# A change to a kernel

A Trainium2 kernel in Tile. Each change is traced through the code before it is run; then its result is given, and at the end why.

## The inputs

From the reference program:

~~~python
D_MODEL = 1024
BATCH = 1
SEQ = 512
DEPTH = 1
MIX_WIDTH = D_MODEL
RET_HEADS = 4
RET_DK = MIX_WIDTH // (2 * RET_HEADS)
RET_DV = MIX_WIDTH // (2 * RET_HEADS)
RET_WIDTH = RET_HEADS * RET_DV
RET_CHUNK = 128
DIFF_HEADS = 4
DIFF_DQK = MIX_WIDTH // (4 * DIFF_HEADS)
DIFF_DV = 2 * DIFF_DQK
DIFF_WIDTH = DIFF_HEADS * DIFF_DV
Q_BLOCK = 128
IN_SPLITS = [RET_HEADS * RET_DK, RET_HEADS * RET_DK, RET_WIDTH, RET_WIDTH,
             DIFF_HEADS * 2 * DIFF_DQK, DIFF_HEADS * 2 * DIFF_DQK, DIFF_WIDTH]
IN_COLS = sum(IN_SPLITS)
IN_OFFSETS = [int(o) for o in np.cumsum(IN_SPLITS)[:-1]]
PEER_HEADS = 8
PEER_TOPK = 16
N_KEYS = 128
N_EXPERTS = N_KEYS * N_KEYS
PEER_DQ = 256
PEER_TOKEN_BLOCK = 128
RMS_EPS = 1e-6
NEG_INF = -1e30
CHUNK = 64
EPS = 1e-6
N_HEADS_A = 8
N_KV_A = 2
HEAD_DIM = 64
ROT_DIM = HEAD_DIM // 4
ROPE_THETA = 500000.0
N_IDX_HEADS = 8
IDX_DIM = 32
IDX_ROT_DIM = IDX_DIM // 4
TOPK_MAX = 256
WIDTH_A = N_HEADS_A * HEAD_DIM
N_POOL_GROUPS = 4
def setup_inputs(seed=0):
    out = dict(first_inputs(seed))
    for name, value in second_inputs(seed + 1).items():
        if name != "x":
            out[name + "_2"] = value
    return out
def setup_inputs(seed=0):
    import zlib
    import numpy as np
    out = dict(_drawn_inputs(seed))
    spreads = {}
    factors = {'diff_lambda': 6.481,
     'diff_subln_g': 3.642,
     'norm_ffn_g': 3.312,
     'norm_g_2': 5.734,
     'merge_bias_2': 8.0,
     'q_norm_g_2': 8.0,
     'k_norm_g_2': 8.0}
    for name, (base, spread) in spreads.items():
        noise = np.random.default_rng([zlib.crc32(name.encode()), seed]).standard_normal(out[name].shape)
        drawn = base * np.exp(spread * noise) if base else spread * noise
        out[name] = __import__('jax').numpy.asarray(drawn.astype(out[name].dtype))
    for name, factor in factors.items():
        out[name] = (out[name] * factor).astype(out[name].dtype)
    return out
~~~

## The kernel

This version passes the check below. Parts that the changes do not touch are left out, as marked.

~~~python
from contextlib import ExitStack
import numpy as np
import concourse.bass as bass
import concourse.tile as tile
from concourse import mybir
F32 = mybir.dt.float32
F32R = mybir.dt.float32r
BF16 = mybir.dt.bfloat16
F16 = mybir.dt.float16
I32 = mybir.dt.int32
U32 = mybir.dt.uint32
AF = mybir.ActivationFunctionType
OP = mybir.AluOpType
AX = mybir.AxisListType
P = 128
D = 1024
T = 512
NT = T // P
EPS = 1e-6
NEG = -1e30
GONE = -3e38
TWO_PI = 2.0 * np.pi
LI = 0.8 - 0.6 * float(np.exp(-0.0))
def shape_constants():
# ... lines 25 to 36 left out
    parts["row"] = np.tile(np.arange(float(P)), (P, 1))
    half = r // 64
    parts["blk"] = np.where(half[None, :] <= half[:, None], 0.0, NEG)
    parts["iota"] = np.tile(np.arange(16.0), (P, 1))
    fa = np.float32(500000.0) ** (-np.arange(8, dtype=np.float32) / np.float32(8))
    fi = np.float32(500000.0) ** (-np.arange(4, dtype=np.float32) / np.float32(4))
    parts["freq"] = np.tile(np.concatenate([fa, fi]).astype(np.float32), (P, 1))
    cnt = np.stack([1.0 / np.minimum(np.arange(16) + 1, w) for w in (2, 4, 8, 16)])
    parts["icnt"] = np.tile(cnt.reshape(1, -1), (P, 1))
    at, out = {}, []
    n = 0
    for k, v in parts.items():
        v = np.asarray(v, np.float32)
        at[k] = (n, v.shape[1])
        n += v.shape[1]
        out.append(v)
    return np.ascontiguousarray(np.concatenate(out, axis=1)), at
def bcast_rows(ap, n):
    return bass.AP(tensor=ap.tensor, offset=ap.offset, ap=[[0, P], [1, n]])
class Net:
    def __init__(self, tc, ctx, a, const_at, dbg=None):
# ... lines 58 to 61 left out
        pool = lambda name, bufs=1, **k: ctx.enter_context(tc.tile_pool(name=name, bufs=bufs, **k))
# ... lines 63 to 66 left out
        self.ident = self.const(self.keep, "ident")
        self.xs, self.ei, self.gw, self.s = {}, {}, {}, {}
        self.xd = [self.dram.tile([P, D], F32, name=f"xd{t}") for t in range(NT)]
        self.xnd = {t: self.dram.tile([P, D], F32, name=f"xnd{t}") for t in GATHER}
        self.half = self.keep.tile([P, 16], F32, name="half")
        nc.gpsimd.memset(self.half, -0.5)
        self.picks, self.act = {}, {}
        self.turn = 0
        self.whole = True
        self.last = None
    def behind(self):
        return self.tc.issue_after(self.last.ins) if self.last else ExitStack()
    def load(self, pool, ts, src):
        for t in ts:
            xt = pool.tile([P, D], F32, name=f"x{t % 3}")
            self.nc.sync.dma_start(xt, src(t))
            self.xs[t] = xt
    def const(self, pool, name, **k):
        o, n = self.const_at[name]
        t = pool.tile([P, n], F32, name="c_" + name, **k)
        self.nc.sync.dma_start(t, self.a["consts"][:, o:o + n])
        return t
    def row(self, pool, ap, n, name, **k):
        t = pool.tile([P, n], F32, name=name, **k)
        self.nc.sync.dma_start(t, bcast_rows(ap, n))
        return t
    def show(self, name, ap, idx=None):
        if name in self.dbg:
            o = self.a["dbg_" + name]
            self.nc.sync.dma_start(o if idx is None else o[idx], ap)
    def acc(self):
        return self.ps.tile([P, 512], F32, name="acc", bufs=4)
    def sc(self):
        return self.ps.tile([P, 512], F32, name="sc", bufs=2)
    def sa(self, i):
        return self.acc() if i % 2 else self.sc()
    def tr(self):
        return self.ps.tile([P, 4, P], F32, name="tr", bufs=2)
    def split(self, hi, lo, src, eng=None):
        self.nc.scalar.activation(hi, src, AF.Copy)
        (eng or self.nc.vector).tensor_tensor(lo, src, hi.bitcast(F32), OP.subtract)
    def rstd(self, ss, n, width):
        nc = self.nc
        ms = self.wk.tile([P, 16], F32, name="ms", bufs=3)
        nc.vector.tensor_scalar(ms[:, :n], ss, 1.0 / width, EPS, op0=OP.mult, op1=OP.add)
        r = self.wk.tile([P, 16], F32, name="rstd", bufs=3)
        self.root = nc.gpsimd.tensor_tensor(r[:, :n], ms[:, :n], self.half[:, :n], OP.pow)
        return r
    def norm(self, out, x, g, scratch=None):
        nc = self.nc
        ss = self.wk.tile([P, 1], F32, name="ss", bufs=3)
        nc.scalar.activation(out if scratch is None else scratch, x, AF.Square, accum_out=ss)
        r = self.rstd(ss, 1, D)
        nc.vector.scalar_tensor_tensor(out, x, r[:, :1], g, op0=OP.mult, op1=OP.mult)
    def tsplit(self, hl, src, k0, i, bank=None, whole=None):
        nc = self.nc
        for j in range(0, src.shape[1] // P, 4):
# ... lines 124 to 127 left out
            if len(hl) == 1:
                nc.scalar.activation(hl[0][at], p, AF.Copy)
            else:
                self.split(hl[0][at], hl[1][at], p)
            if whole is not None:
                nc.scalar.activation(whole[:, j:j + 4, :], p, AF.Copy)
    def pair(self, n):
        if n == 1 and self.whole:
            if self.lone:
                return self.tp.tile([P, 8, P], F32, name="Tone"),
            return self.tp.tile([P, 8, P], F32, name="Thi", padded_shape=[P, 8, self.tpn * P]),
        hi = self.tp.tile([P, 8, n * P], F32R, name="Thi", padded_shape=[P, 8, self.tpn * P])
        lo = self.tp.tile([P, 8, n * P], F32R, name="Tlo", padded_shape=[P, 8, self.tpn * P])
        return hi, lo
    def weights(self, w, c0, n, nk, whole=False):
        nc = self.nc
        v = lambda b: b[:, :2 * n].rearrange("p (a n) -> p a n", a=2)
        for kk in range(0, nk, 2):
            self.turn += 1
            if whole and self.turn % 3:
                raw = v(self.ws.tile([P, D], F32R, name=("whi", "wlo")[self.turn % 3 - 1], bufs=3)).bitcast(F32)
            else:
                raw = v(self.ws.tile([P, D], F32, name="raw", bufs=self.nraw))
            self.loaded = nc.sync.dma_start(raw, w[kk * P:(kk + 2) * P, c0:c0 + n].rearrange("(a p) n -> p a n", p=P))
            parts = [raw]
            if not whole:
                parts = [v(self.ws.tile([P, D], F32R, name=x, bufs=3)) for x in ("whi", "wlo")]
                self.split(*parts, raw, nc.gpsimd if self.turn % self.lo_of[1] < self.lo_of[0] else None)
            for i in range(2):
                yield kk + i, [x[:, i, :] for x in parts]
    @staticmethod
    def passes(x, w):
        if len(x) == 1:
            return [(x[0], w[0])]
        return [(x[0], w[0]), (x[0], w[1]), (x[1], w[0])]
    def proj(self, hl, w, c0, n, nk, ntile, evac, k0=0):
        ps = [self.acc() for _ in range(ntile)]
        for k, parts in self.weights(w, c0, n, nk, len(hl) == 1):
            for i in range(ntile):
                ws = self.passes([x[:, k0 + k, i * P:(i + 1) * P] for x in hl], parts)
                for q, (x, y) in enumerate(ws):
                    self.nc.tensor.matmul(ps[i][:, :n], x, y, start=k == 0 and q == 0,
                                          stop=k == nk - 1 and q == len(ws) - 1)
        for i in range(ntile):
            evac(i, ps[i][:, :n])
    def projT(self, hl, w, c0, ntile, dst, scales, pool):
        nc = self.nc
        ncol = ntile * P
        if ntile == 1 and len(hl) == 2:
            def evac(i, p):
                t = pool.tile([P, 512], F32, name="once", bufs=OB, padded_shape=[P, 640])
                nc.scalar.activation(t, p, AF.Copy)
                q = self.tr()
                for c in range(4):
                    nc.tensor.transpose(q[:, c, :], t[:, c * P:(c + 1) * P], self.ident)
                if len(set(scales)) == 1:
                    nc.scalar.activation(dst, q, AF.Copy, scale=scales[0])
                else:
                    for c in range(4):
                        nc.scalar.activation(dst[:, c, :], q[:, c, :], AF.Copy, scale=scales[c])
            self.proj(hl, w, c0, 512, 8, 1, evac)
            return
        ps = [self.acc() for _ in range(4)]
        for k, parts in self.weights(w, c0, 512, 8, len(hl) == 1):
            for c in range(4):
                ws = self.passes([x[:, c * P:(c + 1) * P] for x in parts], [x[:, k, :] for x in hl])
                for q, (x, y) in enumerate(ws):
                    nc.tensor.matmul(ps[c][:, :ncol], x, y, start=k == 0 and q == 0, stop=k == 7 and q == len(ws) - 1)
        for c in range(4):
            nc.scalar.activation(dst[:, c, :], ps[c][:, :ncol], AF.Copy, scale=scales[c])
    def mixer_setup(self, pool):
        nc, a = self.nc, self.a
        self.b1 = pool
        self.rkT = pool.tile([P, 4, T], F32, name="rkT")
        self.dkT = pool.tile([P, 4, T], F32, name="dkT")
        self.rv = pool.tile([P, NT, 512], F32, name="rv")
        self.dv = pool.tile([P, NT, 512], F32, name="dv")
# ... lines 205 to 207 left out
        lam = pool.tile([P, 4], F32, name="lam")
        with self.tc.tile_pool(name="lp", bufs=1) as lpp:
            lp = self.row(lpp, a["diff_lambda"], 256, "lp")
            scr = lpp.tile([P, 64], F32, name="scr")
# ... lines 212 to 220 left out
    def masks(self):
        self.rmask, self.abias = self.const(self.b1, "ret"), self.const(self.b1, "ali")
    def mixer(self, ts):
# ... lines 224 to 229 left out
        hl = self.pair(n)
# ... lines 231 to 233 left out
        for i, t in enumerate(ts):
            h = self.hn.tile([P, D], F32, name="h")
            self.norm(h, self.xs[t], g)
            self.tsplit(hl, h, 0, i)
        if t0 == 0:
            self.masks()
        with tc.tile_pool(name="mq", bufs=1) as mq, tc.tile_pool(name="mw", bufs=2) as mw:
            dqT = mq.tile([P, 4, n * P], F32, name="dqT")
            mix = mq.tile([P, n, D], F32, name="mixed")
            def put(dst, i0=0, f=AF.Copy):
                return lambda i, p: nc.scalar.activation(dst[:, i0 + i, :], p, f)
            if t0:
                self.lo_of = LO2F
            self.projT(hl, w, 2560, n, self.dkT[:, :, cols], [1.0] * 4, self.hn)
            self.lead = self.loaded
            if t0 and LO2N == 1:
                self.lo_of = LO2
            self.proj(hl, w, 3072, 512, 8, n, put(self.dv, t0))
            if t0 and LO2N == 2:
                self.lo_of = LO2
            self.projT(hl, w, 2048, n, dqT, [64 ** -0.5 / s for s in slopes], mw)
            if MARK == 1: self.last = self.last or self.loaded
            soft, heads = {}, {}
            def front(i, t, h):
                w_ = (t + 1) * P
                pe = []
                sm = mw.tile([P, 2], F32, name="sm", bufs=DEEP + 2)
# ... lines 261 to 265 left out
                r = mw.tile([P, 3], F32, name="rc", bufs=DEEP + 2)
# ... lines 267 to 270 left out
            def back(i, t, h):
                if h == 0:
                    heads[0] = mw.tile([P, 512], F32, name="heads", bufs=1)
                e, r = soft.pop((i, h))
                aT = self.transposed(mw, e, t + 1)
                o = self.tr()[:, 0, :]
                for j in range(t + 1):
                    nc.tensor.matmul(o, aT[:, j, :], self.dv[:, j, h * P:(h + 1) * P], start=j == 0, stop=j == t)
                nc.scalar.activation(heads[0][:, h * P:(h + 1) * P], o, AF.Copy, scale=r)
                if h == 3:
                    self.headnorm(heads[0], lambda h: self.gs, mix[:, i, 512:1024])
# ... lines 282 to 284 left out
            qT = mq.tile([P, 4, n * P], F32, name="rqT")
            sg = mq.tile([P, n, 512], F32, name="sg")
# ... lines 287 to 294 left out
            for i, t in enumerate(ts):
# ... lines 296 to 298 left out
                for h in range(4):
# ... lines 300 to 303 left out
                    pt = mw.tile([P, w_], F32, name="PT", padded_shape=[P, T])
# ... lines 305 to 311 left out
            for c in (0, 512):
                def add(i, p):
                    x = self.xs[ts[i]][:, c:c + 512]
                    nc.vector.tensor_tensor(x, p, x, OP.add)
                self.proj(hl, self.a["w_out"][0], c, 512, 8, n, add)
            for t in ts:
                self.show("x1", self.xs[t], slice(t * P, (t + 1) * P))
    def expo(self, pool, s, bias, n, sm, name, scale=1.0, bufs=2):
        nc = self.nc
        e = pool.tile([P, n], F32, name=name, padded_shape=[P, T], bufs=bufs)
        mx = pool.tile([P, 1], F32, name="mx", bufs=4)
        nc.vector.tensor_tensor_reduce(e, s, bias, -scale, -GONE, OP.add, OP.min, accum_out=mx)
        nc.scalar.activation(e, e, AF.Exp, bias=mx, scale=-1.0, accum_out=sm)
        return e
    def transposed(self, pool, src, n):
        nc = self.nc
        p = self.tr()
        for j in range(n):
            nc.tensor.transpose(p[:, j, :], src[:, j * P:(j + 1) * P], self.ident)
        t = pool.tile([P, n, P], F32, name="aT", padded_shape=[P, 4, P])
        nc.scalar.activation(t, p[:, :n, :], AF.Copy)
        return t
    def headnorm(self, o, scale, dst):
        nc = self.nc
        ss = self.wk.tile([P, 4], F32, name="hss", bufs=3)
        for h in range(4):
            s = slice(h * P, (h + 1) * P)
            nc.scalar.activation(dst[:, s], o[:, s], AF.Square, accum_out=ss[:, h:h + 1])
        r = self.rstd(ss, 4, P)
        for h in range(4):
            s = slice(h * P, (h + 1) * P)
            nc.vector.scalar_tensor_tensor(dst[:, s], o[:, s], r[:, h:h + 1], scale(h), op0=OP.mult, op1=OP.mult)
    def top16(self, lists):
        nc = self.nc
        for r in (slice(0, 8), slice(8, 16)):
            for v, ix, src in lists:
                nc.vector.max(v[:, r], src)
            for v, ix, src in lists:
                nc.vector.max_index(ix[:, r], v[:, r], src)
            if r.start == 0:
                for v, ix, src in lists:
                    nc.vector.match_replace(src, v[:, r], src, GONE)
    def select_setup(self, pool):
        nc = self.nc
        iota = self.const(pool, "iota")
        self.iota = self.keep.tile([P, 16], BF16, name="iotab")
        nc.vector.tensor_copy(self.iota, iota)
        self.skT = pool.tile([P, 16, P], F32, name="skT")
        for j in range(0, 16, 4):
            sk = self.skT[:, j:j + 4, :]
            with self.tc.issue_after(self.lead.ins):
                nc.sync.dma_start(sk, self.a["peer_subkeys"][0, j // 2:j // 2 + 2].rearrange("h p k d -> k (h p) d"))
            p = self.tr()
# ... lines 365 to 367 left out
    def scores(self, ts, sp, sw):
        nc, a, tc = self.nc, self.a, self.tc
        n = len(ts)
        hl = self.pair(n)
        with self.behind():
            g = self.row(sw, a["norm_ffn_g"], D, "grow", bufs=1)
        for i, t in enumerate(ts):
            xn = sw.tile([P, D], F32, name="xnt")
            self.norm(xn, self.xs[t], g)
            o = DENSE.index(t) * P if t in DENSE else None
            self.tsplit(hl, xn, 0, i, whole=None if o is None else self.xw[:, :, o:o + P])
            if t in GATHER:
                nc.sync.dma_start(self.xnd[t], xn)
            nc.sync.dma_start(self.xd[t], self.xs[t])
        self.normed = self.root.ins
        for t in ts:
            st = sp.tile([P, 16, P], F32, name=f"s{t}", bufs=1)
            self.s[t] = st
        for b in range(4):
            qT = sw.tile([P, 4, n * P], F32, name="pqT")
            self.projT(hl, a["peer_wq"][0], b * 512, n, qT, [1.0] * 4, sw)
            for i, t in enumerate(ts):
# ... lines 390 to 393 left out
                nc.scalar.activation(self.s[t][:, 4 * b:4 * b + 4, :].rearrange("p a b -> p (a b)"), p, AF.Copy)
        return hl
    def select(self, t, sw, idx, parts=1):
        nc = self.nc
        n = 8 // parts
        flat = lambda x: x.rearrange("p a b -> p (a b)")
        dense = t not in GATHER
        eng = [nc.gpsimd if t and c in SPOOL else nc.vector for c in "abcdefgh"]
        if not dense:
            ei, gws = self.picks[t]
            self.ei[t], self.gw[t] = ei, flat(gws)
        for part in range(parts):
            h0 = part * n
            full, f3 = [P, n, 16, 16], [P, n, 16]
            v = sw.tile([P, n, 2, 16], F32, name="v")
            ix = sw.tile([P, n, 2, 16], U32, name="ix")
            self.top16([(v[:, h, q, :], ix[:, h, q, :], self.s[t][:, 2 * (h0 + h) + q, :])
                        for h in range(n) for q in range(2)])
            cand = sw.tile([P, n, 136], F32, name="cand", bufs=1)
# ... lines 413 to 417 left out
            cv = sw.tile(f3, F32, name="cv")
            ci = sw.tile(f3, U32, name="ci")
            self.top16([(cv[:, h, :], ci[:, h, :], cand[:, h]) for h in range(n)])
            ixb = sw.tile([P, n, 2, 16], BF16, name="ixb", bufs=1)
            eng[2].tensor_copy(ixb, ix)
            cu = sw.tile([P, 3, n, 16], U32, name="cu", bufs=1)
# ... lines 424 to 426 left out
            cf = sw.tile([P, 3, n, 16], F32, name="cf", bufs=1)
            nc.vector.tensor_copy(cf, cu)
            ab = sw.tile([P, 2, n, 16], BF16, name="ab", bufs=1)
            d = sw.tile(f3, F32, name="d", bufs=1)
# ... lines 431 to 434 left out
            fnd = sw.tile([P, 3, n, 16], F32, name="fnd", bufs=2)
            for q in range(2):
                oh = sw.tile(full, BF16, name="oh", bufs=1)
# ... lines 438 to 442 left out
                nc.vector.tensor_tensor(fnd[:, q], oh[:, :, :, 0], oh[:, :, :, 1], OP.add)
            gw = fnd[:, 2] if dense else gws[:, h0:h0 + n]
            sm = sw.tile([P, n], F32, name="gsm")
            eng[7].tensor_tensor(gw, cv, cv[:, :, 0:1].to_broadcast(f3), OP.subtract)
# ... lines 447 to 450 left out
            if not dense:
                nc.vector.scalar_tensor_tensor(ei[:, h0 * 16:(h0 + n) * 16], flat(fnd[:, 0]), 128.0, flat(fnd[:, 1]),
                                               op0=OP.mult, op1=OP.add)
        if dense:
            self.show("gw", flat(gw), slice(t * P, (t + 1) * P))
            p = self.wide()
            for j in range(3):
                self.picked = nc.tensor.transpose(p[:, j, :], flat(fnd[:, j]), self.ident).ins
            o = DENSE.index(t) * P
            nc.scalar.activation(idx[:, 0:2, o:o + P], p[:, 0:2, :], AF.Copy)
            nc.scalar.activation(self.gk[:, o:o + P], p[:, 2, :], AF.Copy)
    def room(self, t, pool):
        self.picks[t] = pool.tile([P, P], I32, name=f"ei{t}"), pool.tile([P, 8, 16], F32, name=f"gw{t}")
        self.act[t] = pool.tile([P, P], F32, name=f"act{t}")
    def gather(self, t, hold):
        nc, a = self.nc, self.a
        ei, gw = self.ei[t], self.gw[t]
        act = self.act[t]
        pause = self.normed if t == 0 else None
        xn = self.ga.tile([P, D], F32, name="gx", bufs=1)
        nc.sync.dma_start(xn, self.xnd[t])
        for k in range(P):
            r = self.fetch(a["peer_u"][0], ei, k, self.mark if k >= hold else pause if k >= PAUSE else None)
            nc.vector.scalar_tensor_tensor(r, r, 1.0, xn, op0=OP.mult, op1=OP.mult, accum_out=act[:, k:k + 1])
        nc.scalar.activation(act, act, AF.Gelu)
        nc.vector.tensor_tensor(act, act, gw, OP.mult)
        x = self.ga.tile([P, D], F32, name="gx", bufs=1)
        nc.sync.dma_start(x, self.xd[t])
        for k in range(P):
            r = self.fetch(a["peer_v"][0], ei, k, self.mark if P + k >= hold else pause)
            nc.vector.scalar_tensor_tensor(x, r, act[:, k:k + 1], x, op0=OP.mult, op1=OP.add)
        if t == GATHER[-1]:
            self.xs = {t: x}
        else:
            nc.sync.dma_start(self.xd[t], x)
    def fetch(self, src, ei, k, hold):
        r = self.ga.tile([P, D], F32, name="rows", bufs=ROWS)
        with self.tc.issue_after(hold) if hold else ExitStack():
            self.nc.gpsimd.indirect_dma_start(out=r, out_offset=None, in_=src,
                                              in_offset=bass.IndirectOffsetOnAxis(ap=ei[:, k:k + 1], axis=0))
        return r
    def spread(self, idx, sa, sb, gb):
        nc = self.nc
        full = [P, P, 4]
        cr = gb.tile([P, 4, P], F32, name="A", bufs=AB)[:, 0, :]
        o, _ = self.const_at["row"]
        nc.sync.dma_start(cr, self.a["consts"][:, o:o + P])
        row4 = gb.tile(full, F16, name="row4", bufs=1)
        nc.scalar.activation(row4, cr[:, :, None].to_broadcast(full), AF.Copy)
        for t in range(0, sa.shape[2], 4):
            p = self.acc()
            E1 = gb.tile(full, F16, name="E1", bufs=AB)
            E2 = gb.tile([P, 4, P], F32, name="E2", bufs=AB)
            A = gb.tile([P, 4, P], F32, name="A", bufs=AB)
            nc.vector.tensor_tensor(E1, row4, idx[:, 0, None, t:t + 4].to_broadcast(full), OP.is_equal)
            nc.vector.tensor_tensor(E2, row4.rearrange("p a t -> p t a"),
                                    idx[:, 1, t:t + 4, None].to_broadcast(E2.shape), OP.is_equal)
            for i in range(4):
                nc.scalar.activation(A[:, i, :], E1[:, :, i], AF.Copy, scale=self.gk[:, t + i:t + i + 1])
            for i in range(4):
                nc.tensor.matmul(p[:, i * P:(i + 1) * P], E2[:, i, :], A[:, i, :], start=True, stop=True)
            g = p.rearrange("p (t a) -> p a t", t=4)
            d = sa[:, :, t:t + 4]
            nc.vector.tensor_tensor(d, g[:, 0:EARLY, :], d, OP.mult)
            if t % 16:
                nc.vector.tensor_copy(sb[:, :, t:t + 4], g[:, EARLY:, :])
            else:
                nc.scalar.activation(sb[:, :, t:t + 4], g[:, EARLY:, :], AF.Copy)
            if t == HOLD:
                self.sb_last = sb[:, 0, t:t + 1]
                self.hold(gb)
    def wide(self):
        return self.ps.tile([P, 4, P], F32, name="acc", bufs=4)
    def up(self, e, hl, nt, dst, pool, half, bank=None):
        nc = self.nc
        u = self.st.tile([P, D], F32, name="raw", bufs=RAW)
        nc.sync.dma_start(u, self.a["peer_u"][0, e * P:(e + 1) * P, :])
        h = self.sc()
        for f in range(2):
            uT = [pool.tile([P, 4, P], x.dtype, name="uT", bufs=half) for x in hl]
            self.tsplit(uT, u[:, f * 512:(f + 1) * 512], 0, 0, bank)
            for k in range(4):
                ps = self.passes([x[:, k, :] for x in uT], [x[:, 4 * f + k, 0:nt] for x in hl])
                for q, (x, y) in enumerate(ps):
                    nc.tensor.matmul(h[:, :nt], x, y, start=f == k == q == 0, stop=f == 1 and k == 3 and q == len(ps) - 1)
        nc.scalar.activation(dst, h[:, :nt], AF.Gelu)
    def hold(self, gb):
        t = gb.tile([P, 1], F32, name="held")
        self.mark = self.nc.gpsimd.tensor_copy(t, self.sb_last).ins
    def early(self, e, hl, nt, wp, bufs, pool, half):
        w = wp.tile([P, nt], F32, name="w", bufs=bufs)
        self.up(e, hl, nt, w, pool, half)
        return w
    def dense(self, ts, hl, sa, sb, dn, ue):
        nc, a = self.nc, self.a
        n = len(ts)
        nt = n * P
        mm = nc.tensor.matmul
        slot = lambda e: sa[:, e, :] if e < EARLY else sb[:, e - EARLY, :]
        V = {}
        def vp(e):
            V[e] = dn.tile([P, D], F32, name="v", bufs=VB)
            nc.sync.dma_start(V[e], a["peer_v"][0, e * P:(e + 1) * P, :])
        def op(e):
            v, w = [V.pop(e)], [slot(e)]
            if e % MIX[1] < MIX[0]:
                for x in (v, w):
                    hl_ = [dn.tile(list(x[0].shape), F32R, name=f"h{x[0].shape[1]}", bufs=1),
                           dn.tile(list(x[0].shape), F32R, name=f"l{x[0].shape[1]}", bufs=1)]
                    self.split(*hl_, x[0])
                    x[:] = hl_
            for i in range(n):
                for c in range(2):
                    ps = self.passes([x[:, i * P:(i + 1) * P] for x in w], [x[:, c * 512:(c + 1) * 512] for x in v])
                    for q, (x, y) in enumerate(ps):
                        mm(o[i][c], x, y, start=e == q == 0, stop=e == P - 1 and q == len(ps) - 1)
        o = [[self.acc() for _ in range(2)] for _ in range(n)]
        for e in range(VB - 1):
            vp(e)
        done = first = EARLY + WX
        for e in range(P):
            if e + VB - 1 < P:
                vp(e + VB - 1)
            op(e)
            while done < P and done - first < (e + 1) * (P - first) / LASTUP:
                nc.vector.tensor_tensor(slot(done), slot(done), self.early(done, hl, nt, dn, 1, ue, HALFE), OP.mult)
                done += 1
        self.sums = dict(zip(ts, o))
    def after(self, t):
        nc = self.nc
        if t in self.xs:
            x = self.xs[t]
        else:
            x = self.hn.tile([P, D], F32, name="x2")
            nc.sync.dma_start(x, self.xd[t])
        for c, o in enumerate(self.sums.pop(t, ())):
            h = x[:, c * 512:(c + 1) * 512]
            nc.vector.tensor_tensor(h, o, h, OP.add)
        self.show("x2", x, slice(t * P, (t + 1) * P))
        return x
    def rope_tables(self, pool, keep):
        nc, a = self.nc, self.a
        pi = pool.tile([P, NT], I32, name="pi")
        nc.sync.dma_start(pi, a["positions_2"][0].rearrange("(n p) -> p n", p=P))
        freq = self.const(pool, "freq")
        pf = pool.tile([P, NT], F32, name="pf")
        nc.vector.tensor_copy(pf, pi)
        full = [P, NT, 12]
        ang = pool.tile(full, F32, name="ang")
        nc.vector.tensor_tensor(ang, pf[:, :, None].to_broadcast(full), freq[:, None, :].to_broadcast(full), OP.mult)
        k = pool.tile(full, F32, name="kk")
# ... lines 602 to 610 left out
        sin = keep.tile(full, F32, name="sin")
        cos = keep.tile(full, F32, name="cos")
# ... lines 613 to 620 left out
    def rope(self, pool, x, n, half, cos, sin):
        nc = self.nc
        f = [P, n, half]
        t1, t2 = x[:, :, 0:half], x[:, :, half:2 * half]
        c, s = cos[:, None, :].to_broadcast(f), sin[:, None, :].to_broadcast(f)
        w = pool.tile([P, 4, n, half], F32, name=f"rope{half}", bufs=1)
        nc.vector.tensor_tensor(w[:, 0], t1, c, OP.mult)
        nc.vector.tensor_tensor(w[:, 1], t2, s, OP.mult)
        nc.vector.tensor_tensor(w[:, 2], t1, s, OP.mult)
        nc.vector.tensor_tensor(w[:, 3], t2, c, OP.mult)
        nc.vector.tensor_tensor(t1, w[:, 0], w[:, 1], OP.subtract)
        nc.vector.tensor_tensor(t2, w[:, 2], w[:, 3], OP.add)
    def second_setup(self, pool):
        nc, a = self.nc, self.a
        self.gains = [self.row(self.hn, a[x], D, x, bufs=1) for x in ("final_norm_g", "norm_g_2")]
        self.psc = self.row(pool, a["pool_scale_2"], 512, "psc")
        gqk = pool.tile([P, 2, 64], F32, name="gqk")
        nc.sync.dma_start(gqk[:, 0], bcast_rows(a["q_norm_g_2"], 64))
        nc.sync.dma_start(gqk[:, 1], bcast_rows(a["k_norm_g_2"], 64))
        nc.vector.tensor_scalar(gqk[:, 0], gqk[:, 0], 64 ** -0.5, None, op0=OP.mult)
        self.gqk = gqk
        self.blk = self.const(pool, "blk")
        self.icnt = self.const(pool, "icnt")
        self.pw = pool.tile([P, 4, P], F32, name="pw")
        nc.sync.dma_start(self.pw, a["pool_w_2"][0].rearrange("g c d -> c g d"))
        self.kT = pool.tile([P, T], F32, name="kT2")
        self.kiT = pool.tile([P, T], F32, name="kiT")
        self.vn = pool.tile([P, NT, P], F32, name="vn")
        self.tail = pool.tile([P, 4, 16], F32, name="tail")
        nc.gpsimd.memset(self.tail, 0.0)
    def second(self, ts, bp, bw):
        nc, a = self.nc, self.a
# ... lines 653 to 656 left out
        hl = self.pair(n)
        g_fin, g_2 = self.gains
        G = bp.tile([P, n, 2 * D], F32, name="G", padded_shape=[P, GN, 2 * D])
        for i, t in enumerate(ts):
            x = self.after(t)
            h = G[:, i, 0:D] if i else self.hn.tile([P, D], F32, name="h2", bufs=1)
# ... lines 663 to 668 left out
        qk = bp.tile([P, n, 640], F32, name="qk", padded_shape=[P, GN, 640])
        qi = bp.tile([P, n, 296], F32, name="qi", padded_shape=[P, GN, 296])
        za = bp.tile([P, n, 512], F32, name="za", padded_shape=[P, GN, 512])
        zb = bp.tile([P, n, 512], F32, name="zb", padded_shape=[P, GN, 512])
        uT = bp.tile([P, 4, wide], F32, name="uT", padded_shape=[P, 4, 16 + GN * P])
        def put_q(i, p):
            nc.scalar.activation(qk[:, i, 0:512], p, AF.Copy)
        def put_kv(i, p):
            nc.scalar.activation(qk[:, i, 512:640], p[:, 0:128], AF.Copy)
            nc.vector.tensor_copy(self.vn[:, ts[i], :], p[:, 128:256])
            nc.vector.tensor_copy(qi[:, i, 0:20], p[:, 256:276])
        def put_qi(i, p):
            nc.scalar.activation(qi[:, i, 20:296], p, AF.Copy)
        self.proj(hl, w, 788, 276, 8, n, put_qi)
        self.proj(hl, w, 512, 276, 8, n, put_kv)
        qT = bp.tile([P, 4, ncol], F32, name="qT2", padded_shape=[P, 4, GN * P])
        qiT = bp.tile([P, 2, ncol], F32, name="qiT", padded_shape=[P, 2, GN * P])
        for i, t in enumerate(ts):
# ... lines 687 to 689 left out
            kr = bw.tile([P, 4, 32], F32, name="kr", bufs=1)
            nc.gpsimd.tensor_copy(kr, y[:, 8:9, :].to_broadcast([P, 4, 32]))
            p = self.tr()
            for c in range(2):
                nc.tensor.transpose(p[:, c, :], qi[:, i, c * P:(c + 1) * P], self.ident)
            nc.tensor.transpose(p[:, 2, :], kr.rearrange("p a d -> p (a d)"), self.ident)
            nc.scalar.activation(qiT[:, :, i * P:(i + 1) * P], p[:, 0:2, :], AF.Copy)
            nc.scalar.activation(self.kiT[:, t * P:(t + 1) * P], p[:, 2, :], AF.Copy)
        bm = self.index(ts, qiT, qi, bw)
        self.proj(hl, w, 0, 512, 8, n, put_q)
        for i, t in enumerate(ts):
            x = qk[:, i, :].rearrange("p (h d) -> p h d", d=64)
            sq = bw.tile([P, 10, 64], F32, name="once", bufs=OB)
            nc.vector.tensor_tensor(sq, x, x, OP.mult)
            ss = bw.tile([P, 10], F32, name="qss")
            nc.vector.tensor_reduce(ss, sq, AX.X, OP.add)
            r = self.rstd(ss, 10, 64)
            nc.vector.tensor_tensor(x, x, r[:, :10, None].to_broadcast([P, 10, 64]), OP.mult)
            nc.vector.tensor_tensor(x[:, 0:8], x[:, 0:8], self.gqk[:, 0, None, :].to_broadcast([P, 8, 64]), OP.mult)
            nc.vector.tensor_tensor(x[:, 8:10], x[:, 8:10], self.gqk[:, 1, None, :].to_broadcast([P, 2, 64]), OP.mult)
            self.rope(bw, x, 10, 8, self.cos[:, t, 0:8], self.sin[:, t, 0:8])
            xr = bw.tile([P, 4, 2, 64], F32, name="once", bufs=OB, padded_shape=[P, 5, 2, 64])
            nc.gpsimd.tensor_copy(xr, x[:, 0:8].rearrange("p (g c) d -> p c g d", g=2))
            p = self.tr()
            for c in range(4):
                nc.tensor.transpose(p[:, c, :], xr[:, c].rearrange("p g d -> p (g d)"), self.ident)
            nc.scalar.activation(qT[:, :, i * P:(i + 1) * P], p, AF.Copy)
            p = self.tr()
            nc.tensor.transpose(p[:, 0, :], qk[:, i, 512:640], self.ident)
            nc.scalar.activation(self.kT[:, t * P:(t + 1) * P], p[:, 0, :], AF.Copy)
        def put_za(i, p):
            nc.scalar.activation(za[:, i, :], p, AF.Silu)
        def put_zb(i, p):
            nc.scalar.activation(zb[:, i, :], p, AF.Silu)
            nc.gpsimd.tensor_tensor(zb[:, i, :], zb[:, i, :], self.psc, OP.mult)
        self.proj(hl, w, 1064, 512, 8, n, put_za)
        nc.vector.tensor_copy(uT[:, :, 0:16], self.tail)
        self.projT(hl, w, 1576, n, uT[:, :, 16:], [1.0] * 4, bw)
        nc.vector.tensor_copy(self.tail, uT[:, :, ncol:])
        self.proj(hl, w, 2088, 512, 8, n, put_zb)
        av = qk[:, :, 0:512]
        self.attend(ts, qT, bm, av, bw)
        for b in range(4):
            mb = self.row(bw, a["merge_bias_2"][0, b // 2, (b % 2) * 512:], 512, "once", bufs=OB, padded_shape=[P, 640])
            def put_g(i, p):
                d = G[:, i, b * 512:(b + 1) * 512]
                nc.vector.tensor_tensor(d, p, mb, OP.add)
                nc.scalar.activation(d, d, AF.Sigmoid)
            self.proj(hl, w, 2600 + b * 512, 512, 8, n, put_g)
        hl = self.pair(n)
        pl = self.pooled(uT, t0, ncol, bw)
        for i, t in enumerate(ts):
            p = self.acc()
            for c in range(4):
                nc.tensor.matmul(p[:, c * P:(c + 1) * P], pl[:, c, i * P:(i + 1) * P], self.pw[:, c, :], start=True, stop=True)
            bv = bw.tile([P, 512], F32, name="once", bufs=OB, padded_shape=[P, 640])
            nc.vector.tensor_tensor(bv, p, zb[:, i, :], OP.mult)
            self.show("b2", bv, slice(t * P, (t + 1) * P))
            self.tsplit(hl, bv, 4, i, self.wide)
        for c in (0, 512):
            def put_b(i, p):
                d = G[:, i, D + c:D + c + 512]
                nc.vector.tensor_tensor(d, p, d, OP.mult)
            self.proj(hl, a["w_branch_b_2"][0], c, 512, 4, n, put_b, k0=4)
        for i, t in enumerate(ts):
            nc.vector.tensor_tensor(av[:, i, :], av[:, i, :], za[:, i, :], OP.mult)
            self.show("a2", av[:, i, :], slice(t * P, (t + 1) * P))
            self.tsplit(hl, av[:, i, :], 0, i)
        for c in (0, 512):
            def put_a(i, p):
                d, o = G[:, i, c:c + 512], G[:, i, D + c:D + c + 512]
                nc.vector.tensor_tensor(d, p, d, OP.mult)
                nc.vector.tensor_tensor(d, o, d, OP.add)
            self.proj(hl, a["w_branch_a_2"][0], c, 512, 4, n, put_a)
        hl = self.pair(n)
        for i in range(n):
            self.tsplit(hl, G[:, i, 0:D], 0, i)
        for c in (0, 512):
            def put_o(i, p):
                o = bw.tile([P, 512], F32, name="once", bufs=OB, padded_shape=[P, 640])
                nc.sync.dma_start(o, self.xd[ts[i]][:, c:c + 512])
                nc.vector.tensor_tensor(o, p, o, OP.add)
                nc.sync.dma_start(a["out"][0, ts[i] * P:(ts[i] + 1) * P, c:c + 512], o)
            self.proj(hl, a["w_out_2"][0], c, 512, 8, n, put_o)
    @staticmethod
    def staged(steps, front, back):
        for k in range(len(steps) + DEEP):
            if k < len(steps):
                front(*steps[k])
            if k >= DEEP:
                back(*steps[k - DEEP])
    def index(self, ts, qiT, qi, pool):
        nc = self.nc
        sel = {}
        for i, t in enumerate(ts):
# ... lines 785 to 788 left out
            isc = pool.tile([P, n], F32, name="isc", padded_shape=[P, T])
            for h in range(8):
# ... lines 791 to 793 left out
                rl = pool.tile([P, n], F32, name="rl", padded_shape=[P, T])
                nc.scalar.activation(rl, s[:, :n], AF.Relu)
                if h == 0:
                    nc.vector.tensor_scalar(isc, rl, wi[:, 0:1], None, op0=OP.mult)
                else:
                    nc.vector.scalar_tensor_tensor(isc, rl, wi[:, h:h + 1], isc, op0=OP.mult, op1=OP.add)
            nc.vector.tensor_tensor(isc[:, n - P:n], isc[:, n - P:n], self.blk, OP.add)
            sel[t] = isc
        for _ in range(16):
            for isc in sel.values():
                m8 = pool.tile([P, 8], F32, name="m8", bufs=4)
                nc.vector.max(m8, isc)
                nc.vector.match_replace(isc, m8, isc, GONE)
        for isc in sel.values():
            nc.vector.tensor_scalar(isc, isc, GONE / 2, NEG, op0=OP.is_gt, op1=OP.mult)
        return {**sel, 0: self.blk}
    def attend(self, ts, qT, bm, av, pool):
        nc = self.nc
        sums, soft = {}, {}
        def front(i, t, h):
            n = (t + 1) * P
            if h == 0:
                sums[i] = pool.tile([P, 8], F32, name="asm")
            r = slice(64 * (h // 4), 64 * (h // 4) + 64)
            s = self.sc()
            nc.tensor.matmul(s[:, :n], qT[r, h % 4, i * P:(i + 1) * P], self.kT[r, :n], start=True, stop=True)
            sm = sums[i][:, h:h + 1]
            soft[i, h] = self.expo(pool, s[:, :n], bm[t][:, :n], n, sm, "pe", bufs=PEB)
            nc.vector.reciprocal(sm, sm)
        def back(i, t, h):
            eT = self.transposed(pool, soft.pop((i, h)), t + 1)
            o = self.tr()[:, 0, 0:64]
            for j in range(t + 1):
                nc.tensor.matmul(o, eT[:, j, :], self.vn[:, j, 64 * (h // 4):64 * (h // 4) + 64],
                                 start=j == 0, stop=j == t)
            nc.scalar.activation(av[:, i, h * 64:(h + 1) * 64], o, AF.Copy, scale=sums[i][:, h:h + 1])
        self.staged([(i, t, h) for i, t in enumerate(ts) for h in range(8)], front, back)
    def pooled(self, uT, t0, ncol, pool):
        nc = self.nc
        wide = 16 + ncol
        for c in range(4):
            u = uT[:, c, :]
            w = 2 << c
            cur, lead = u, 0
            for step in range(c + 1):
                sh = 1 << step
                nx = pool.tile([P, wide], F32, name="psum_", padded_shape=[P, 16 + GN * P])
                lead += sh
                nc.vector.tensor_tensor(nx[:, lead:], cur[:, lead:], cur[:, lead - sh:wide - sh], OP.add)
                cur = nx
            if t0 == 0:
                f = pool.tile([P, 16], F32, name="pfirst")
                nc.vector.tensor_tensor(f, cur[:, 16:32], self.icnt[:, c * 16:(c + 1) * 16], OP.mult)
                nc.vector.tensor_tensor(f, f, u[:, 16:32], OP.subtract)
            nc.vector.scalar_tensor_tensor(u[:, 16:], cur[:, 16:], 1.0 / w, u[:, 16:], op0=OP.mult, op1=OP.subtract)
            if t0 == 0:
                nc.vector.tensor_copy(u[:, 16:32], f)
        return uT[:, :, 16:]
ROWS = 4
RAW = 3
HALFE = 4
WX = 9
DEEP = 1
PEB = 2
P0B = 2
VB = 2
EARLY = 37
MIX = (1, 2)
LASTUP = 124
LO1 = (0, 1)
LO2 = (0, 1)
LO2F = (1, 2)
LO2N = 3
LO3 = (1, 1)
HOLD = 252
HOLDS = [168, 0]
AB = 3
DENSE = [1, 2]
GATHER = [0, 3]
WHOLE = True
OB = 2
SPOOL = "d"
WHOLE0 = True
PAUSE = 128
SP0 = 2
SP3 = 1
MARK = 4
GROUPS = [[0, 1, 2], [3]]
GN = max(len(g) for g in GROUPS)
def build(tc, a, const_at, dbg=None):
    with ExitStack() as ctx:
        n = Net(tc, ctx, a, const_at, dbg)
        pool = lambda name, bufs=1, **k: tc.tile_pool(name=name, bufs=bufs, **k)
        n.ga = ctx.enter_context(pool("ga", 2, side="right"))
        n.room(0, ctx.enter_context(pool("g0", side="right")))
        first(n, pool, ctx)
        n.tpn, n.nraw, n.whole, n.lone, n.lo_of = GN, 3, WHOLE, False, LO3
        with pool("tp2") as n.tp, pool("hn2", 2) as n.hn, pool("ws2") as n.ws, pool("b2") as b2, \
                pool("bp") as bp, pool("bw", 2) as bw:
            for t, hold in zip(GATHER, HOLDS):
                n.gather(t, hold)
            n.second_setup(b2)
            for ts in GROUPS:
                n.second(ts, bp, bw)
def first(n, pool, ctx):
    n.tpn, n.nraw = 3, 4
    n.whole, n.lone = WHOLE0, True
    nd = len(DENSE) * P
    with ExitStack() as right:
        with pool("xe") as n.xe, pool("tp1") as n.tp, pool("ws1") as n.ws, pool("sk") as sk:
            with pool("b1") as b1, pool("hn") as n.hn:
                n.mixer_setup(b1)
                n.lo_of = LO1
                n.mixer([0])
                n.select_setup(sk)
                with pool("sp") as sp, pool("se", 2) as se:
                    with pool("sw", 2) as sw:
                        n.scores([0], sp, sw)
                    n.select(0, se, None, SP0)
                n.lo_of = LO2
                n.mixer([1, 2, 3])
            g3 = ctx.enter_context(pool("g3", side="right"))
            n.room(3, g3)
            n.st = right.enter_context(pool("st", side="right"))
            picks = right.enter_context(ExitStack())
            ix = picks.enter_context(pool("idx", side="right"))
            idx = ix.tile([P, 2, nd], F16, name="idx")
            n.gk = ix.tile([P, nd], F32, name="gk")
            n.xw = ix.tile([P, 8, nd], F32, name="xw")
            keys = ExitStack()
            late = keys.enter_context(pool("late", side="right"))
            se = keys.enter_context(pool("se", side="right"))
            with pool("sw", 2) as sw:
                n.scores([1, 2, 3], late, sw)
            with pool("rt") as rt:
                n.rope_tables(rt, g3)
        with pool("ue") as ue, pool("sa") as sap:
            sa = sap.tile([P, EARLY, nd], F32, name="sa")
            for e in range(EARLY):
                n.up(e, [n.xw], nd, sa[:, e, :], ue, HALFE, n.wide if e % 2 else None)
            for t in DENSE + [3]:
                n.select(t, se, idx, SP3 if t == 3 else 1)
            keys.close()
            with pool("sb") as sbp:
                sb = sbp.tile([P, P - EARLY, nd], F32, name="sb")
                with pool("gb", 2) as gb:
                    with n.tc.issue_after(n.picked):
                        ahead = [n.early(EARLY + i, [n.xw], nd, gb, WX, ue, HALFE) for i in range(WX)]
                    n.spread(idx, sa, sb, gb)
                    for i, w in enumerate(ahead):
                        n.nc.vector.tensor_tensor(sb[:, i, :], sb[:, i, :], w, OP.mult)
                with pool("dx") as dx:
                    dh = [dx.tile([P, 8, nd], F32R, name=f"dh{i}") for i in range(2)]
                    n.split(*dh, n.xw)
                    picks.close()
                    with pool("dn", 2) as dn:
                        n.dense(DENSE, dh, sa, sb, dn, ue)
_INS = ["x", "norm_mix_g", "w_in", "diff_lambda", "diff_subln_g", "w_out", "norm_ffn_g", "peer_wq", "peer_subkeys",
        "peer_u", "peer_v", "final_norm_g", "positions_2", "norm_g_2", "w_in_2", "merge_bias_2", "q_norm_g_2",
        "k_norm_g_2", "pool_w_2", "pool_scale_2", "w_branch_a_2", "w_branch_b_2", "w_out_2"]
def kernel(**inputs):
    import concourse.bacc as _bacc
    from concourse.bass_utils import run_bass_kernel_spmd as _run
    nc = _bacc.Bacc("TRN2", target_bir_lowering=False, num_devices=1)
    consts, const_at = shape_constants()
    arrays, a = {}, {}
    for name in _INS:
        v = np.ascontiguousarray(inputs[name])
        arrays["in_" + name] = v
        a[name] = nc.dram_tensor("in_" + name, v.shape, mybir.dt.from_np(v.dtype), kind="ExternalInput").ap()
    arrays["consts"] = consts
    a["consts"] = nc.dram_tensor("consts", consts.shape, F32, kind="ExternalInput").ap()
    a["out"] = nc.dram_tensor("out", (1, T, D), F32, kind="ExternalOutput").ap()
    with tile.TileContext(nc, schedule_with_timeline_sim=True) as tc:
        build(tc, a, const_at)
    r = _run(nc, [arrays], core_ids=[0])
    return r.results[0]["out"]
~~~

## The check

Each version is built for the chip and then run in the instruction-level simulator with its race detector on. The run must end, and the outputs must be finite and agree with the reference within bounds. A version can fail by a data race, a semaphore race, a deadlock, NaN or inf, wrong values, a read of memory that it has not written, or a refusal by the build. The simulator fills memory that was never written with NaN and refuses most reads of bytes that still belong to an earlier tile. Tile gives a tile its slot at its first write; tiles of one tag take their slots in the order in which the code first writes them, while other ready work may be reordered; a deadlock over slots is found when the kernel is built.

## Change 1, to the kernel above

~~~diff
--- before.py
+++ after.py
@@ -477,6 +477,9 @@
         x = self.ga.tile([P, D], F32, name="gx", bufs=1)
         nc.sync.dma_start(x, self.xd[t])
         for k in range(P):
+            if t == GATHER[-1] and k == REST:
+                yield
+                hold, self.mark = 0, self.scaled
             r = self.fetch(a["peer_v"][0], ei, k, self.mark if P + k >= hold else pause)
             nc.vector.scalar_tensor_tensor(x, r, act[:, k:k + 1], x, op0=OP.mult, op1=OP.add)
         if t == GATHER[-1]:
@@ -533,10 +536,15 @@
                 ps = self.passes([x[:, k, :] for x in uT], [x[:, 4 * f + k, 0:nt] for x in hl])
                 for q, (x, y) in enumerate(ps):
                     nc.tensor.matmul(h[:, :nt], x, y, start=f == k == q == 0, stop=f == 1 and k == 3 and q == len(ps) - 1)
-        nc.scalar.activation(dst, h[:, :nt], AF.Gelu)
+        h = h[:, :nt]
+        nc.scalar.activation(h if dst is None else dst, h, AF.Gelu)
+        return h
     def hold(self, gb):
         t = gb.tile([P, 1], F32, name="held")
         self.mark = self.nc.gpsimd.tensor_copy(t, self.sb_last).ins
+    def link(self, e, hl, nt, dst, pool, half):
+        h = self.up(e, hl, nt, None, pool, half)
+        self.nc.vector.tensor_tensor(dst, dst, h, OP.mult)
     def early(self, e, hl, nt, wp, bufs, pool, half):
         w = wp.tile([P, nt], F32, name="w", bufs=bufs)
         self.up(e, hl, nt, w, pool, half)
@@ -567,7 +575,7 @@
         o = [[self.acc() for _ in range(2)] for _ in range(n)]
         for e in range(VB - 1):
             vp(e)
-        done = first = EARLY + WX
+        done = first = EARLY + WX + LINK
         for e in range(P):
             if e + VB - 1 < P:
                 vp(e + VB - 1)
@@ -721,7 +729,7 @@
             nc.scalar.activation(za[:, i, :], p, AF.Silu)
         def put_zb(i, p):
             nc.scalar.activation(zb[:, i, :], p, AF.Silu)
-            nc.gpsimd.tensor_tensor(zb[:, i, :], zb[:, i, :], self.psc, OP.mult)
+            self.scaled = nc.gpsimd.tensor_tensor(zb[:, i, :], zb[:, i, :], self.psc, OP.mult).ins
         self.proj(hl, w, 1064, 512, 8, n, put_za)
         nc.vector.tensor_copy(uT[:, :, 0:16], self.tail)
         self.projT(hl, w, 1576, n, uT[:, :, 16:], [1.0] * 4, bw)
@@ -853,6 +861,8 @@
 RAW = 3
 HALFE = 4
 WX = 9
+LINK = 0
+REST = 56
 DEEP = 1
 PEB = 2
 P0B = 2
@@ -891,10 +901,12 @@
         with pool("tp2") as n.tp, pool("hn2", 2) as n.hn, pool("ws2") as n.ws, pool("b2") as b2, \
                 pool("bp") as bp, pool("bw", 2) as bw:
             for t, hold in zip(GATHER, HOLDS):
-                n.gather(t, hold)
+                n.rest = n.gather(t, hold)
+                next(n.rest, None)
             n.second_setup(b2)
             for ts in GROUPS:
                 n.second(ts, bp, bw)
+                next(n.rest, None)
 def first(n, pool, ctx):
     n.tpn, n.nraw = 3, 4
     n.whole, n.lone = WHOLE0, True
@@ -942,6 +954,8 @@
                     n.spread(idx, sa, sb, gb)
                     for i, w in enumerate(ahead):
                         n.nc.vector.tensor_tensor(sb[:, i, :], sb[:, i, :], w, OP.mult)
+                for e in range(EARLY + WX, EARLY + WX + LINK):
+                    n.link(e, [n.xw], nd, sb[:, e - EARLY, :], ue, HALFE)
                 with pool("dx") as dx:
                     dh = [dx.tile([P, 8, nd], F32R, name=f"dh{i}") for i in range(2)]
                     n.split(*dh, n.xw)
~~~

### Trace

1. The diff, hunk by hunk.
 - `gather`: a `yield` is added in the second loop for `t == GATHER[-1]` and `k == REST`, followed by a rebinding of `hold` and `self.mark`. It touches tags "rows" and "gx", `act`, `ei`, and the time at which the tail of the function runs.
 - `up`: slices `h`, allows `dst is None`, and returns `h` (PSUM tag "sc").
 - `link`: a new method that multiplies a slice of `sb` by a PSUM result.
 - `dense`: `first` becomes `EARLY + WX + LINK`.
 - `put_zb`: keeps the GpSimd instruction as `self.scaled`.
 - Constants: `LINK = 0`, `REST = 56`.
 - `build`: gather becomes `n.rest = n.gather(t, hold)` with `next(n.rest, None)`, and one more `next` follows each group.
 - `first`: a loop over `range(EARLY + WX, EARLY + WX + LINK)`.

2. `link` and `dense`. `LINK` is 0, so the loop is `range(46, 46)` and never runs. `first` is 37 + 9 + 0 = 46 as before. Experts 0 to 36 come from `sa`, 37 to 45 from `ahead`, and 46 to 127 from `early`. Nothing changes.

3. `up`. Every live caller passes a real `dst`: `sa[:, e, :]` or the tile `w`. The ScalarE read of `h[:, :nt]` covers the same 256 columns as before. The returned value is unused.

4. Is the generator driven to its end? For t = 0 the test `t == GATHER[-1]` is 0 == 3, false, so no yield is met. `next(n.rest, None)` runs all 128 fetches of each loop and the final `else` branch, writing `self.xd[0]`. For t = 3 the first `next` runs the "u" loop, the Gelu, the load of `self.xd[3]` into "gx" and fetches k = 0 to 55 of "v", then yields. After `second([0, 1, 2])` the second `next` runs k = 56 to 127 and the tail. After `second([3])` the generator is exhausted and the default None is returned. All 128 terms are added, in the same order.

5. The resumed fetches. `hold` becomes 0, so `P + k >= hold` is true for k = 56 (184 >= 0) through k = 127, and `issue_after(self.scaled)` is used. `self.scaled` was set by `put_zb` in group one, last at i = 2, before the resume. The fetches are issued on GpSimd and so is `scaled`, so the added edge points backwards in code order. Tag "rows" has 4 slots and its tiles are still first written in code order. `n.ga` is entered on `ctx` in `build`, so "gx" and "rows" are alive, and `ei3`, `gw3` and `act3` live in `g3`, also on `ctx`. This part holds.

6. What else did the tail of gather(3) do before `second` ran? Its last lines are `if t == GATHER[-1]: self.xs = {t: x}`. That is an assignment of a fresh dictionary, not an addition. In the earlier version it ran before `second([0, 1, 2])`. Now it runs after. So what does `self.xs` hold during group one?

7. Writers of `self.xs` on the printed lines: `self.xs ... = {}` in `__init__`, `self.xs[t] = xt` in `load`, and the assignment in `gather`. `load` must have run for tiles 0, 1, 2 and 3, since `mixer` uses `self.norm(h, self.xs[t], g)` for [0] and then [1, 2, 3], and `scores` uses the same entries and `nc.sync.dma_start(self.xd[t], self.xs[t])`. No printed line of `first`, `select`, `spread`, `dense`, or the t = 0 gather deletes an entry. The calls to `load` and some lines of `mixer`, `scores` and `second` are left out; no printed line shows a clearing there. On the printed lines the dictionary is {0, 1, 2, 3} of first-block tiles when group one starts.

8. Reading: `after(0)` runs `if t in self.xs: x = self.xs[t]`. It was false for 0, 1 and 2 before, so the load of `self.xd[t]` into "x2" was taken. Now it is true, so x is the old tile named `x{t % 3}`. Tile 0 is "x0", and tile 3 is also "x0" (3 % 3 = 0). `load` passes no `bufs`; the pool it is given is on a left-out line. The `xe` pool has one buffer and no other printed use, and it closes within `first`.

9. Would the value at least be right? For t = 1 and 2 `self.xd[t]` was a copy of `self.xs[t]`, so the numbers would agree. For t = 0 `gather(0)` put its sum in "gx" and then in `self.xd[0]`; `self.xs[0]` has none of the expert sum. Even with the bytes intact, rows 0 to 127 would lose the expert contribution of the first block. So the read is a fault in any case; the slot question comes first.

10. The slots. A tile's release depends on all its accessors. The release of tile 0 therefore now waits for the read in `second`, since `x = self.after(t)` feeds the normalisation into `h2` (the exact lines there are left out). The load of tile 3 into "x0" needs that release if the tag has one slot. But `h2` lies in `hn2`, opened after `first` closes, and the group's weights and `G` need the space and results of the first block. `scores([1, 2, 3])` needs `self.xs[3]`; `gather(3)` needs `self.xnd[3]` from it; `dense` uses PSUM tag "acc" whose slots `second` takes later in order.

11. The cycle: tile 3's load waits for tile 0's release, that release waits for the read in `second([0, 1, 2])`, and that read sits behind storage that is given up only after mixer and scores of tile 3 have run. The same shape holds for "x1" and "x2" against the later pools that take over the closed pool's space: `after(1)` even writes that tile with `nc.vector.tensor_tensor(h, o, h, OP.add)`. Nothing can run to break it, and a slot deadlock is found at build.

12. Were the closed tile instead released at pool exit without regard to the late read, the read would meet bytes of a later tile, or the build would object to the dead handle; if neither, tile 0's rows would be wrong. These are the alternatives, in falling order.

13. `put_zb` itself: the GpSimd operands are `zb` and `psc`, both SBUF, so that operation is legal and unchanged.

14. Weighing: the generator mechanics, the fetch edges and the dead `LINK` code hold. The moved `self.xs = {t: x}` does not: `after` for tiles 0, 1 and 2 reaches tiles of the first block on every schedule. The forecast is failure, most probably as a slot deadlock found by the build, with a refused stale read second and wrong values for tile 0 behind it.

Verdict before the run: it deadlocks (chance of passing: 6 in 100).

### Result

The version deadlocked.

~~~text
DeadlockException: Deadlock detected!
Tile x0_1111 (needed by I-1112, InstDMACopy from kernel.py::82) is waiting for a slot of tag 'x0' (without tag= or offset=, a tile's tag is its name) of pool 'xe' (bufs=1); all of that tag's slots are held by x0_125.
Tile whi_1285 (needed by I-1287, InstActivation from kernel.py::106) is waiting for a slot of tag 'whi' (without tag= or offset=, a tile's tag is its name) of pool 'ws1' (bufs=3); all of that tag's slots are held by whi_1195, whi_1225, whi_1255.
Tile raw_1392 (needed by I-1393, InstDMACopy from kernel.py::151) is waiting for a slot of tag 'raw' (without tag= or offset=, a tile's tag is its name) of pool 'ws1' (bufs=4); all of that tag's slots are held by raw_1283, raw_1320, raw_1344, raw_1368.
If the tiles on a line above must be live at the same time, raise bufs= for their tag or give some of them another tag.
  line 981, in kernel: with tile.TileContext(nc, schedule_with_timeline_sim=True) as tc:
~~~

## Trying a fix

Step 11 names this fault. x0_1111 is tile 3's load in pool 'xe'; x0_125 is tile 0, kept by the late read in after(0). The whi_1285 and raw_1392 lines are likely work stalled behind it. A repair must empty self.xs before the yield, ahead of group one.

~~~diff
--- before.py
+++ after.py
@@ -479,4 +479,5 @@
         for k in range(P):
             if t == GATHER[-1] and k == REST:
+                self.xs = {}
                 yield
                 hold, self.mark = 0, self.scaled
~~~

With self.xs empty at the yield, after(0), after(1) and after(2) load self.xd[t] into "x2", as before the change. The resumed tail then sets {3: x} before second([3]), so tile 3 keeps its "gx" sum. No tile or byte is added. The remaining risk is the split itself: "gx" and the four "rows" slots span group one, and the 72 later fetches follow self.scaled, which was traced earlier, so no cycle is expected. Chance of passing: 90 in 100.

The patched version passed the check.

The run confirms the cure in the simulator (the patched version was not run on a chip). The change is kept whole. "No tile or byte is added" is false against the failing version: loads into "x2" return there, as in the kernel before the change. That x0_1111 and x0_125 are tiles 3 and 0 rests on left-out `load` calls. "A repair must empty self.xs before the yield" is too strict: clearing `self.xs` in `build` after the `yield`, before `second_setup`, would also do.

## Why change 1 failed

The rule is Tile's: a slot is given to the next tile of its tag only after every access traced on the tile that holds it, however late that access stands in the code. Before the change, `self.xs = {t: x}` ran for t = 3 ahead of `second([0, 1, 2])`, so `after` took its `else` branch for tiles 0, 1 and 2, and no access in `second` reached an "x0" tile of pool `xe`.

On a chip. The build stops while the instructions are being ordered, so no program exists and nothing reaches a chip.

The trace in hindsight. The forecast was right. Steps 6 to 8 decided it: the late assignment, the surviving entries and the true branch in `after`. Steps 10 and 11 gave the wait for the "x0" slot that the message shows; the message does not print the late read, and the passing patch, which removes it, bears it out. Step 8 left the slot count of "x0" open and pointed to pool `xe`; the message settles both. That `load` fills tiles 0 to 3 rests on left-out lines; two tiles of "x0" fit it. None of the alternatives in step 12 was reached. The wrong values of step 9, tile 0 without its expert sum, never showed in a run; the patched version does not have them, because the cleared dictionary sends tile 0 to `self.xd[0]`.

To carry over. When a function that ends by replacing shared state is turned into a generator, check every reader that now runs between the `yield` and that tail: a stale tile handle read there extends the tile's life and can starve its tag of slots, most easily a tag with one slot.
